# Swapping the DMA queues of an interleave kernel: loads issued from the Activation queue, stores from SP, with the closing semaphore reset adapted

A Trainium2 kernel in Tile, reviewed for correctness before it was run.

## The reference

~~~python
import numpy as np
def setup_inputs():
    batch, seq, dim = 32, 256, 1024
    return {
        "x": np.random.randn(batch, seq, dim).astype(np.float32),
        "y": np.random.randn(batch, seq, dim).astype(np.float32),
    }
def reference(x: np.ndarray, y: np.ndarray) -> np.ndarray:
    batch, seq, dim = x.shape
    result = np.zeros((batch, seq, dim * 2), dtype=np.float32)
    result[..., 0::2] = x
    result[..., 1::2] = y
    return result.astype(np.float32)
import numpy as _np_drawn
_drawn = setup_inputs
def setup_inputs():
    _np_drawn.random.seed(255864058)
    return _drawn()
~~~

## The kernel before

This version passed the check below.

~~~python
import concourse.bass as bass
import concourse.tile as tile
from concourse import mybir
def _interleave(nc, x, y, out):
    P = 128
    W = 8192
    H = W // 2
    total = 1
    for s in x.shape:
        total *= s
    n = total // (P * W)
    assert n * P * W == total
    def rows(ap, names, k):
        flat = ap.rearrange("b s d -> (b s d)")
        return flat[k * names : (k + 1) * names].rearrange("(p w) -> p w", p=P)
    fp32 = mybir.dt.float32
    xt = [nc.alloc_sbuf_tensor(f"xt{b}", [P, W], fp32).ap() for b in (0, 1)]
    yt = [nc.alloc_sbuf_tensor(f"yt{b}", [P, W], fp32).ap() for b in (0, 1)]
    ot = [nc.alloc_sbuf_tensor(f"ot{b}", [P, W], fp32).ap() for b in (0, 1)]
    xsem = [nc.alloc_semaphore(f"xsem{b}") for b in (0, 1)]
    hsem = nc.alloc_semaphore("hsem")
    ysem = [nc.alloc_semaphore(f"ysem{b}") for b in (0, 1)]
    woven = nc.alloc_semaphore("woven")
    osem = [nc.alloc_semaphore(f"osem{b}") for b in (0, 1)]
    xs = [rows(x, P * W, k) for k in range(n)]
    ys = [rows(y, P * W, k) for k in range(n)]
    os_ = [rows(out, 2 * P * W, k) for k in range(n)]
    Q = W // 4
    def parts(k, h):
        return [slice(0, W)] if k or h else [slice(0, Q), slice(Q, W)]
    def stored(k, h):
        return 16 * sum(len(parts(j, h)) for j in range(k))
    nc.sync.dma_start(out=xt[0][:, :H], in_=xs[0][:, :H]).then_inc(xsem[0], 16)
    nc.scalar.dma_start(out=xt[0][:, H:], in_=xs[0][:, H:]).then_inc(hsem, 16)
    for k in range(n):
        b = k % 2
        if k >= 2:
            nc.sync.wait_ge(woven, 4 * (k - 2) + 3)
        if k:
            nc.sync.dma_start(out=xt[b], in_=xs[k]).then_inc(xsem[b], 16)
        if k >= 2:
            nc.sync.wait_ge(woven, 4 * (k - 2) + 4)
        nc.sync.dma_start(out=yt[b], in_=ys[k]).then_inc(ysem[b], 16)
    for k in range(n):
        b = k % 2
        for h in (0, 1):
            c = slice(h * H, (h + 1) * H)
            if h == 0:
                nc.vector.wait_ge(xsem[b], 16 * (k // 2 + 1))
            elif k == 0:
                nc.vector.wait_ge(hsem, 16)
            if k:
                nc.vector.wait_ge(osem[h], stored(k, h))
            nc.vector.tensor_copy(out=ot[h][:, 0::2], in_=xt[b][:, c]).then_inc(woven, 1)
            if h == 0:
                nc.vector.wait_ge(ysem[b], 16 * (k // 2 + 1))
            nc.vector.tensor_copy(out=ot[h][:, 1::2], in_=yt[b][:, c]).then_inc(woven, 1)
    for k in range(n):
        for h in (0, 1):
            nc.scalar.wait_ge(woven, 4 * k + 2 * (h if k else 1) + 2)
            for c in parts(k, h):
                nc.scalar.dma_start(
                    out=os_[k][:, h * W : (h + 1) * W][:, c], in_=ot[h][:, c]
                ).then_inc(osem[h], 16)
    nc.scalar.wait_ge(osem[0], stored(n, 0))
    used = sorted(s.num for s in [*xsem, hsem, *ysem, woven, osem[0]])
    assert used == list(range(used[0], used[-1] + 1)), used
    nc.scalar.sem_clear(range(used[0], used[-1] + 1))
    nc.sync.nop(nofuse=True).wait_op(osem[1], stored(n, 1), "sem-ge").then_inc(
        osem[1], -stored(n, 1)
    )
def kernel_body(tc, x, y, out):
    nc = tc.nc
    tc.close()
    tc.compile()
    _interleave(nc, x, y, out)
    blocks = nc.main_func.blocks
    for engine in (mybir.EngineType.SP, mybir.EngineType.Activation):
        opening = blocks[0].instructions
        at, moved = next(
            (b, i)
            for b in blocks[1:]
            for i in b.instructions
            if i.engine == engine and i.opcode == "DMACopy"
        )
        assert not (moved.sync_info and moved.sync_info.on_wait)
        body = at.instructions
        body.remove(moved)
        gate = next(
            n
            for n, i in enumerate(opening)
            if i.engine == engine and i.opcode == "Drain"
        )
        opening.insert(gate, moved)
        at.instructions = body
        blocks[0].instructions = opening
_INS = ['x', 'y']
_OUTS = [((32, 256, 2048), 'float32')]
def kernel(**inputs):
    import numpy as _np
    import concourse.bacc as _bacc
    import concourse.tile as _tile
    from concourse import mybir as _mybir
    from concourse.bass_utils import run_bass_kernel_spmd as _run
    nc = _bacc.Bacc("TRN2", target_bir_lowering=False, num_devices=1)
    arrays, args = {}, []
    for name in _INS:
        a = _np.ascontiguousarray(inputs[name])
        if a.dtype.kind in "iu":
            a = a.astype(_np.int64)
        arrays[f"in_{name}_dram"] = a
        args.append(nc.dram_tensor(f"in_{name}_dram", a.shape, _mybir.dt.from_np(a.dtype), kind="ExternalInput").ap())
    for i, (shape, dtype) in enumerate(_OUTS):
        dt = _mybir.dt.from_np(_np.dtype(dtype))
        args.append(nc.dram_tensor(f"out_{i}_dram", shape, dt, kind="ExternalOutput").ap())
    with _tile.TileContext(nc) as tc:
        kernel_body(tc, *args)
    r = _run(nc, [arrays], core_ids=[0])
    got = tuple(r.results[0][f"out_{i}_dram"] for i in range(len(_OUTS)))
    return got[0]
~~~

## The change

The kernel interleaves `x` and `y` along the last axis through double-buffered SBUF tiles, with VectorE writing even and odd columns of `ot[h]`. The change issues the steady stream of loads from the scalar queue and all stores from the sync queue, while the first half tile of `x` still starts on sync. The first store now leaves as soon as its own half is woven, instead of waiting for both halves. A wait on `woven` for its full count is added on scalar ahead of the closing `sem_clear`, because scalar no longer meets that count through its stores.

~~~diff
--- before.py
+++ after.py
@@ -34,14 +34,14 @@
     nc.scalar.dma_start(out=xt[0][:, H:], in_=xs[0][:, H:]).then_inc(hsem, 16)
     for k in range(n):
         b = k % 2
         if k >= 2:
-            nc.sync.wait_ge(woven, 4 * (k - 2) + 3)
+            nc.scalar.wait_ge(woven, 4 * (k - 2) + 3)
         if k:
-            nc.sync.dma_start(out=xt[b], in_=xs[k]).then_inc(xsem[b], 16)
+            nc.scalar.dma_start(out=xt[b], in_=xs[k]).then_inc(xsem[b], 16)
         if k >= 2:
-            nc.sync.wait_ge(woven, 4 * (k - 2) + 4)
-        nc.sync.dma_start(out=yt[b], in_=ys[k]).then_inc(ysem[b], 16)
+            nc.scalar.wait_ge(woven, 4 * (k - 2) + 4)
+        nc.scalar.dma_start(out=yt[b], in_=ys[k]).then_inc(ysem[b], 16)
     for k in range(n):
         b = k % 2
         for h in (0, 1):
             c = slice(h * H, (h + 1) * H)
@@ -56,13 +56,14 @@
                 nc.vector.wait_ge(ysem[b], 16 * (k // 2 + 1))
             nc.vector.tensor_copy(out=ot[h][:, 1::2], in_=yt[b][:, c]).then_inc(woven, 1)
     for k in range(n):
         for h in (0, 1):
-            nc.scalar.wait_ge(woven, 4 * k + 2 * (h if k else 1) + 2)
+            nc.sync.wait_ge(woven, 4 * k + 2 * h + 2)
             for c in parts(k, h):
-                nc.scalar.dma_start(
+                nc.sync.dma_start(
                     out=os_[k][:, h * W : (h + 1) * W][:, c], in_=ot[h][:, c]
                 ).then_inc(osem[h], 16)
+    nc.scalar.wait_ge(woven, 4 * n)
     nc.scalar.wait_ge(osem[0], stored(n, 0))
     used = sorted(s.num for s in [*xsem, hsem, *ysem, woven, osem[0]])
     assert used == list(range(used[0], used[-1] + 1)), used
     nc.scalar.sem_clear(range(used[0], used[-1] + 1))
~~~

## The check

The check is the build for the chip, then a run in the instruction-level simulator with its race detector on. The run must end, and the outputs must be finite and agree with the reference within bounds. The ways it can end:

A. it passes
B. a data race: two accesses to the same memory (SBUF, PSUM or DRAM) that nothing orders, a PSUM bank conflict among them
C. a semaphore race: a wait that different increments can meet, or an increment or clear that is not ordered with a wait and can change what the wait sees
D. deadlock or hang: instructions wait on each other for ever, whether the build finds the cycle, the simulator stops, or the run times out
E. NaN or inf turns up in an output or on the way
F. wrong values: finite, but they differ from the reference by more than the check allows
G. a read of memory that was never written or still holds another tile's data, or an access out of bounds
H. the build refuses the kernel: no space, an operand or instruction that the hardware rules do not allow, or a check of the builder such as low-precision accumulation
I. the chip stops the program with an error

## The review, before the run

Sizes: 8,388,608 elements per input over 128 × 8192 gives n = 8. Six tiles of 32 KiB make 192 KiB per partition, unchanged and within the usable space.

**Loads into `xt` and `yt` (scalar writes, vector reads).** VectorE raises `woven` in the order x/h0, y/h0, x/h1, y/h1, so trip k ends at 4k+4. Reloading `xt[b]` waits for `4 * (k - 2) + 3`, the last x read of trip k-2. `yt[b]` waits for `+ 4`. Both are exact. `xt[0]` is first filled by sync (`xsem[0]`) and scalar (`hsem`). VectorE waits on both before `woven` reaches 3, so the k = 2 overwrite is ordered after both DMAs. Safe.

**`xsem`, `ysem`, `hsem`.** Each reuse of a semaphore is issued only after VectorE has passed the previous wait on it, because the `woven` wait lies between. No later DMA can help to meet an earlier wait. Safe.

**Stores from `ot[h]` (vector writes, sync reads).** `nc.sync.wait_ge(woven, 4 * k + 2 * h + 2)` is the count after both copies of that half. For k = 0, h = 0 it drops from 4 to 2, which still covers `ot[0]`. VectorE rewrites `ot[h]` only after `stored(k, h)`: 16(k+1) for h = 0, since trip 0 has two pieces, and 16k for h = 1. Store k cannot raise `osem[h]` before VectorE has passed its trip k wait. Safe.

**Deadlock in the main loop.** Scalar waits only on vector, sync only on vector, and vector on loads and on earlier stores. There is no cycle.

**Moved opening DMAs.** The first DMACopy on SP and on Activation are still the two wait-free halves of `xt[0]`, so the assert holds and the move is as before.

**Values.** Slices, strides and dtypes are unchanged, and every output column is written before it is stored.

**The closing reset deserves the least trust.** Scalar runs `wait_ge(woven, 4 * n)`, then `wait_ge(osem[0], stored(n, 0))`, then clears `xsem`, `hsem`, `ysem`, `woven` and `osem[0]`.

The clear must come after every wait on those semaphores. VectorE's waits all precede its 32nd increment, so `woven >= 32` covers them. Scalar's own waits are covered by program order.

Sync's waits on `woven` are new in this role. The one for k = 7, h = 0 (value 30) precedes the last `osem[0]` store, so `osem[0] >= 144` covers it. The one for k = 7, h = 1 is `4*7 + 2 + 2 = 32`, and sync performs it after issuing that store. The only events after it are the `osem[1]` store and the final nop, and scalar waits on neither.

Scalar and sync therefore both wait for `woven >= 32`, and scalar may go on to zero it with no edge from sync's wait. If sync were late, it would find 0 and never issue the last store.

Before the change the last `woven` wait sat on scalar itself, ahead of the clear in program order. Sync's waits then ended at 24 and were ordered through the loads, `ysem`, vector and `woven`. The swap removed that ordering. The added `woven` wait restores it for vector only.

In simulated time the hang is unlikely. The 4 MiB store of k = 7, h = 0 starts at `woven` = 30 and needs roughly 10 µs, while two copies of 4096 fp32 elements need about 4 to 9 µs. Sync will probably see 32 before the clear, so values would be right. A detector that demands an ordering of clears against waits should still report it.

**`osem[1]`.** Sync waits for 128 and subtracts 128. VectorE's last wait on it precedes `woven` = 32, which sync has waited for. Safe.

Chances: A 17, B 3, C 73, D 4, E 0, F 1, G 1, H 1, I 0.

Forecast: C.

## The result

The version failed with a semaphore race.

~~~text
SemaphoreRace: Activation (I-210) clears semaphore 105:woven from 32 to 0 and is not ordered after SP (I-207)'s wait for it >= 32, which this update can make false again: on hardware the wait may pass before that, after it, or never.
~~~

## The repair

A later version passed the same check. Against the failing version:

~~~diff
--- before.py
+++ after.py
@@ -20,8 +20,8 @@
     xsem = [nc.alloc_semaphore(f"xsem{b}") for b in (0, 1)]
     hsem = nc.alloc_semaphore("hsem")
     ysem = [nc.alloc_semaphore(f"ysem{b}") for b in (0, 1)]
+    osem = [nc.alloc_semaphore(f"osem{b}") for b in (0, 1)]
     woven = nc.alloc_semaphore("woven")
-    osem = [nc.alloc_semaphore(f"osem{b}") for b in (0, 1)]
     xs = [rows(x, P * W, k) for k in range(n)]
     ys = [rows(y, P * W, k) for k in range(n)]
     os_ = [rows(out, 2 * P * W, k) for k in range(n)]
@@ -62,11 +62,11 @@
                 nc.sync.dma_start(
                     out=os_[k][:, h * W : (h + 1) * W][:, c], in_=ot[h][:, c]
                 ).then_inc(osem[h], 16)
-    nc.scalar.wait_ge(woven, 4 * n)
     nc.scalar.wait_ge(osem[0], stored(n, 0))
-    used = sorted(s.num for s in [*xsem, hsem, *ysem, woven, osem[0]])
+    used = sorted(s.num for s in [*xsem, hsem, *ysem, osem[0]])
     assert used == list(range(used[0], used[-1] + 1)), used
     nc.scalar.sem_clear(range(used[0], used[-1] + 1))
+    nc.sync.nop(nofuse=True).then_inc(woven, -4 * n)
     nc.sync.nop(nofuse=True).wait_op(osem[1], stored(n, 1), "sem-ge").then_inc(
         osem[1], -stored(n, 1)
     )
~~~

## Which parts matter

Each of these was run through the same check:

- only the part of the repair at lines 23 to 24 (from `woven = nc.alloc_semaphore("woven")`) of the failing version: was refused by the build ("AssertionError: [100, 101, 102, 103, 104, 105, 107] /   line 118, in kernel: kernel_body(tc, *args) /   line 77, in kernel_body: _interleave(nc, x, y, out)")
- only the part of the repair at lines 65 to 70 (from `nc.scalar.wait_ge(woven, 4 * n)`) of the failing version: was refused by the build ("AssertionError: [100, 101, 102, 103, 104, 106] /   line 118, in kernel: kernel_body(tc, *args) /   line 77, in kernel_body: _interleave(nc, x, y, out)")

## Why

**The fault.** The change moved the stores, and with them the closing waits on `woven`, from scalar to sync. The reset stayed on scalar: `nc.scalar.sem_clear(range(used[0], used[-1] + 1))`, with `woven` in `used`. The clear now zeroes a semaphore on which another engine may still be waiting, and nothing tells scalar that this wait has passed.

**The arithmetic.** There are n = 8 trips. Sync waits with `nc.sync.wait_ge(woven, 4 * k + 2 * h + 2)`, which gives 32 only for k = 7, h = 1. That is the SP wait in the message. Sync's code order around it is:

1. wait for `woven` >= 30 (k = 7, h = 0);
2. issue the last store that raises `osem[0]`;
3. wait for `woven` >= 32;
4. issue the last `osem[1]` store;
5. run the nop that waits on `osem[1]`.

Scalar passes `nc.scalar.wait_ge(woven, 4 * n)`, which is 32, then `nc.scalar.wait_ge(osem[0], stored(n, 0))`, which is 144, and then clears. The 144 proves that sync issued step 2. The 32 proves that VectorE finished. Neither proves that sync has passed step 3. Two engines waiting for the same value are not ordered by it, so the tool reports "Activation (I-210) clears semaphore 105:woven from 32 to 0" as not ordered after SP's wait.

In the version before, scalar held the wait for 32 itself, ahead of the clear in program order. Sync's highest wait was 4 * 5 + 4 = 24, and VectorE's later progress depended on the load behind it.

**What removes it.** `woven` leaves `used`, and `nc.sync.nop(nofuse=True).then_inc(woven, -4 * n)` takes 32 off it on sync. All of sync's waits on `woven` precede that nop in program order. Scalar's last wait, for 24, gates the y load of trip 7. VectorE needs that load before `woven` can reach 32, so that wait is ordered too. VectorE only increments `woven`, and its 32nd increment has been seen. This is a real ordering, not a way to quiet the check.

**The other lines.** The allocation move orders nothing by itself. It puts `osem[0]` at 105 and `woven` at 107, so that the range 100 to 105 can be cleared without touching `woven`. The runs of parts show that neither piece builds without the other:

- The move alone leaves `woven` in `used` and gives `[100, 101, 102, 103, 104, 105, 107]`.
- The closing lines alone give `[100, 101, 102, 103, 104, 106]`, with `woven` in the gap.

The assertion refuses both. Without it, the range in the second case would still have cleared 105.

Deleting `nc.scalar.wait_ge(woven, 4 * n)` belongs to the cure. Kept beside sync's decrement, it would be a scalar wait for 32 that sync's reset could falsify (not run). Its absence exposes nothing: VectorE's last waits on `xsem`, `hsem`, `ysem` and `osem[0]` come before `woven` = 30, and the last `osem[0]` store follows that count.

**Not settled.** No run shows the late-wait outcome happening. The message concerns ordering, and no output values are printed.

## On a chip

Yes, possibly: if scalar's clear lands before sync has seen 32, sync finds 0 with no increments left, so the last `osem[1]` store is never issued and the kernel hangs. That rests on the code and on the Trainium skill's "Trainium Architecture — The Big Picture", where engines have their own instruction streams and synchronise only through semaphores. How often it would happen is not shown; sync would normally reach the wait early, so it is likely rare.

## The review in hindsight

The forecast was right, and so was the cause. The deciding step was asking, for each wait on a cleared semaphore, which later event proves that it passed. For sync's wait at 32 the review noted that "The only events after it are the `osem[1]` store and the final nop, and scalar waits on neither." It also separated the likely simulated outcome from what an ordering check demands, which kept it from choosing a pass or a hang.

One explanation was loose: "The added `woven` wait restores it for vector only." VectorE has no wait on `woven`, and its last waits on the other cleared semaphores were already covered by `osem[0]` >= 144. What the added wait orders is VectorE's increments 31 and 32 ahead of the clear. This did not affect the forecast, but it hides why the repair can delete that wait.

## What to carry to other kernels

When waits move from one engine to another, recheck every clear or decrement of those semaphores: each wait must precede the reset in program order or through an event that follows the wait. A second engine waiting for the same value orders nothing against the first. The first place to consider for the reset is the engine that holds the last wait; check there that the other engines' waits, and every increment, are ordered before it. If the reset is a range clear, check which numbers the range covers after the set changes.
